# A change to a kernel

A Trainium2 kernel in Tile. Each change is traced through the code before it is run; then its result is given, and at the end why.

## The inputs

From the reference program:

~~~python
D_MODEL = 1024
BATCH = 1
SEQ = 512
DEPTH = 2
N_A = DEPTH // 2
N_B = DEPTH - N_A
RET_HEADS = 4
RET_QK_DIM = D_MODEL // RET_HEADS
RET_V_DIM = 2 * RET_QK_DIM
RET_V_TOTAL = RET_HEADS * RET_V_DIM
RET_CHUNK = 128
A_IN_WIDTH = 2 * D_MODEL + 2 * RET_V_TOTAL
SWA_HEAD_DIM = 64
SWA_Q_HEADS = D_MODEL // SWA_HEAD_DIM
SWA_KV_HEADS = SWA_Q_HEADS // 8
SWA_GROUP = SWA_Q_HEADS // SWA_KV_HEADS
SWA_Q_WIDTH = SWA_Q_HEADS * SWA_HEAD_DIM
KV_WIDTH = SWA_KV_HEADS * SWA_HEAD_DIM
WINDOW = 128
BLOCK = 128
REL_BUCKETS = 32
REL_MAX_DIST = 128
EPS = 1e-6
DEPTH_2 = 1
D_MIX = D_MODEL
MLA_HEADS = 4
MLA_NOPE = 128
MLA_ROPE = 64
MLA_QK = MLA_NOPE + MLA_ROPE
MLA_V = 128
MLA_Q_LORA = 384
MLA_KV_LORA = 256
DIFF_HEADS = 4
DIFF_DQK = 64
DIFF_DV = 2 * DIFF_DQK
IN_MLA = MLA_Q_LORA + MLA_KV_LORA + MLA_ROPE
IN_DIFF_Q = DIFF_HEADS * 2 * DIFF_DQK
IN_DIFF_V = DIFF_HEADS * DIFF_DV
IN_COLS = IN_MLA + 2 * IN_DIFF_Q + IN_DIFF_V
ROPE_THETA = 10000.0
Q_BLOCK = 128
RMS_EPS = 1e-6
def setup_inputs(seed=0):
    out = dict(first_inputs(seed))
    for name, value in second_inputs(seed + 1).items():
        if name != "x":
            out[name + "_2"] = value
    return out
def setup_inputs(seed=0):
    import zlib
    import numpy as np
    out = dict(_drawn_inputs(seed))
    spreads = {}
    factors = {'kv_norm_g': 8.0,
     'k_norm_g': 8.0,
     'b_norm_g': 8.0,
     'b_q_norm_g': 8.0,
     'b_sinks': 6.701,
     'ada_b_2': 4.533,
     'norm1_g_2': 8.0,
     'mla_q_lat_g_2': 22.472,
     'mla_w_q_up_2': 5.953,
     'mla_kv_lat_g_2': 24.598,
     'mla_w_kv_up_2': 3.583,
     'mla_q_g_2': 25.12,
     'mla_k_g_2': 8.0,
     'diff_q_g_2': 64.0,
     'diff_k_g_2': 64.0,
     'diff_lq1_2': 64.0,
     'diff_lk1_2': 64.0,
     'diff_lq2_2': 200.0,
     'diff_lk2_2': 8.0,
     'diff_subln_g_2': 200.0,
     'norm2_g_2': 8.0,
     'peer_w_q_2': 3.006,
     'peer_sub_keys_2': 3.026,
     'peer_u_2': 3.343,
     'peer_v_2': 3.0}
    for name, (base, spread) in spreads.items():
        noise = np.random.default_rng([zlib.crc32(name.encode()), seed]).standard_normal(out[name].shape)
        drawn = base * np.exp(spread * noise) if base else spread * noise
        out[name] = __import__('jax').numpy.asarray(drawn.astype(out[name].dtype))
    for name, factor in factors.items():
        out[name] = (out[name] * factor).astype(out[name].dtype)
    return out
~~~

## The kernel

This version passes the check below. Parts that the changes do not touch are left out, as marked.

~~~python
import itertools
import math
from contextlib import ExitStack
import numpy as np
import concourse.bass as bass
import concourse.tile as tile
from concourse import mybir
from concourse._compat import with_exitstack
from concourse.masks import make_identity
F32 = mybir.dt.float32
F32R = mybir.dt.float32r
BF16 = mybir.dt.bfloat16
I32 = mybir.dt.int32
U32 = mybir.dt.uint32
AF = mybir.ActivationFunctionType
OP = mybir.AluOpType
AX = mybir.AxisListType
P = 128
S = 512
NT = S // P
D = 1024
KT = D // P
ND = NT - 1
W2 = 2 * P
NEG = -1.0e30
EPS = 1e-6
def consts():
    f = np.float32
    out = {}
    ang = (1.0 / (f(10000.0) ** np.linspace(0.0, 1.0, 128, dtype=f))).astype(f)
    pos = np.arange(S, dtype=f)
    a = (pos[None, :] * ang[:, None]).astype(f).astype(np.float64)
    out["xcos"] = np.cos(a).astype(f)
    out["xsin"] = np.sin(a).astype(f)
    gam = 1.0 - 2.0 ** (-5.0 - np.arange(4, dtype=np.float64))
    diff = np.arange(S)[None, :] - np.arange(P)[:, None]
    dec = np.where(diff[:, None, :] >= 0, gam[None, :, None] ** np.maximum(diff, 0)[:, None, :], 0.0) / 16.0
    out["dec"] = dec.astype(f)
    half = 32
    inv = (1.0 / (f(10000.0) ** (np.arange(half, dtype=f) / f(half)))).astype(f)
    a = (np.arange(S, dtype=f)[:, None] * inv[None, :]).astype(f).astype(np.float64)
    out["rcos"] = np.cos(a).astype(f)
    out["rsin"] = np.sin(a).astype(f)
    d = np.arange(384) - 127
    dd = np.maximum(d, 0)
    big = 16 + (np.log(np.maximum(dd, 1).astype(f) / f(16)) / f(math.log(128 / 16)) * f(16)).astype(np.int32)
    bucket = np.where(dd < 16, dd, np.minimum(big, 31))
    oh = np.zeros((64, 384), f)
    ok = (d >= 0) & (d < 128)
    for u in range(384):
        if ok[u]:
            oh[bucket[u], u] = 1.0
        else:
# ... lines 54 to 60 stand in the diff
@with_exitstack
def tile_kernel(ctx: ExitStack, tc: tile.TileContext, I: dict, out: bass.AP):
    nc = tc.nc
    RIGHT = "right"
    cst = ctx.enter_context(tc.tile_pool(name="cst", bufs=1))
    xp = ctx.enter_context(tc.tile_pool(name="xp", bufs=1))
    sm = ctx.enter_context(tc.tile_pool(name="sm", bufs=4))
    dr = ctx.enter_context(tc.tile_pool(name="dr", bufs=1, space=bass.MemoryType.DRAM))
    ac = ctx.enter_context(ExitStack())
    wp = ac.enter_context(tc.tile_pool(name="wp", bufs=1))
    act = ac.enter_context(tc.tile_pool(name="act", bufs=1))
    ps_ = ctx.enter_context(ExitStack())
    pm_ = ctx.enter_context(ExitStack())
    ptp = ps_.enter_context(tc.tile_pool(name="ptp", bufs=2, space=bass.MemoryType.PSUM))
    pmm = pm_.enter_context(tc.tile_pool(name="pmm", bufs=3, space=bass.MemoryType.PSUM, side="right"))
    patt = ps_.enter_context(tc.tile_pool(name="patt", bufs=3, space=bass.MemoryType.PSUM))
    uid = [0]
    def nm(s):
        uid[0] += 1
        return f"{s}_{uid[0]}"
    def mm(o, l, r, a, b):
        return nc.tensor.matmul(o, l, r, start=a, stop=b).ins
    def tp(o, s):
        nc.tensor.transpose(o, s, ident)
    x_sb = cst.tile([P, NT, D], F32, name="x_sb")
# ... lines 86 to 100 left out
    def split(hi, lo, src, scale=None):
# ... lines 102 to 107 left out
    def wload(parts, nk, n, scale=None, pairs=False):
# ... lines 109 to 121 left out
        for k0, kn, raw in raws:
            for k2 in range(0, kn, kp):
# ... lines 124 to 127 left out
                src = raw[:, k2:k2 + k2n, :]
# ... lines 129 to 144 left out
        ps = pmm.tile([P, 512], F32, tag="mm", name=nm("mm"))
# ... lines 146 to 153 left out
        ps = pmm.tile([P, 512], F32, tag="mm", name=nm("mm"))
# ... lines 155 to 170 left out
        ps = ptp.tile([P, 4, P], F32, tag="tp", name=nm("tp"))
# ... lines 172 to 174 left out
    def to_T(src, n, th, tl, t, k0=0):
# ... lines 176 to 184 left out
    def junk(n=D):
        return act.tile([P, D], F32, tag="junk", name=nm("junk"), bufs=4)[:, :n]
# ... lines 187 to 190 left out
    def bcast_row(ap, n, tag, bufs=1, pool=None, eng=None):
# ... lines 192 to 219 left out
        ps = patt.tile([P, 512], F32, tag="att", name=nm("att"))
# ... lines 221 to 241 left out
    with ExitStack() as sa:
        pa = sa.enter_context(tc.tile_pool(name="pa", bufs=1))
# ... lines 244 to 247 left out
        ga = bcast_row(I["a_norm_g"][0], D, "rtmp", pool=pa, eng=nc.sync)
# ... lines 249 to 316 left out
            ps = patt.tile([P, 512], F32, tag="att", name=nm("att"))
# ... lines 318 to 362 left out
        def a_g(h):
            sg = pa.tile([P, NT, 512], F32, tag="sg", name=nm("sg"))
# ... lines 365 to 375 left out
                ps = patt.tile([P, 512], F32, tag="att", name=nm("att"))
# ... lines 377 to 393 left out
        for h in range(4):
# ... lines 395 to 406 left out
            sg = a_g(h)
# ... lines 408 to 411 left out
            for i in range(NT):
                ps = patt.tile([P, 512], F32, tag="att", name=nm("att"))
                for j in range(i + 1):
                    c = slice((i - j) * P, (i - j + 1) * P)
                    mm(ps, pl[j][:, c], vh[:, j, :], j == 0, False)
                    mm(ps, ph[j][:, c], vl[:, j, :], False, False)
                    mm(ps, ph[j][:, c], vh[:, j, :], False, j == i)
                ss = sm.tile([P, 8], F32, tag="ss", name=nm("ss"))
                nc.scalar.activation(junk(512), ps, AF.Square, accum_out=ss[:, 0:1])
                r = rstd(ss[:, 0:1], 1, 1.0 / 512)
                og = junk(512)
                nc.vector.scalar_tensor_tensor(og, ps, r[:, 0:1], sg[:, i, :], op0=OP.mult, op1=OP.mult)
# ... lines 424 to 426 left out
                for c in range(2):
                    ps = gemm_tok(oh, ol, wo[c], 512, 0)
                    xs = x_sb[:, i, c * 512:(c + 1) * 512]
                    nc.vector.tensor_tensor(xs, ps, xs, op=OP.add)
                if h == 3:
                    if i == 0:
                        xh, xl = new_xT()
                    else:
                        norm_b(i - 1, xh, xl)
        norm_b(NT - 1, xh, xl)
# ... lines 437 to 442 stand in the diff
        kT = [pb.tile([P, S], F32, name=f"skT{g}") for g in range(2)]
        vsb = pb.tile([P, NT, P], F32, name="vsb")
        for t in range(NT):
            ps = gemm_tok(xh, xl, ks, 256, t)
            sq = junk(128)
# ... lines 448 to 451 left out
            nc.scalar.copy(vsb[:, t, :], ps[:, 128:256])
            r = rstd(ss[:, 0:2], 2, 1.0 / 64)
            kn = junk(256).rearrange("p (g e d) -> p g e d", g=2, e=2)
            for g in range(2):
                nc.vector.tensor_scalar(kn[:, g], ps[:, g * 64:g * 64 + 64].unsqueeze(1).to_broadcast([P, 2, 64]),
                                        r[:, g:g + 1], None, op0=OP.mult)
            pt = transposes([kn[:, g].rearrange("p a b -> p (a b)") for g in range(2)])
            for g in range(2):
                nc.scalar.activation(kT[g][:, t * P:(t + 1) * P], pt[:, g, :], AF.Copy, scale=gqk[:, 0:1])
        def b_gate(g):
            sg = pb.tile([P, NT, 512], F32, tag="sgb", name=nm("sgb"), bufs=1)
            ks = wchunk([(Wb[:, D + g * 512:D + (g + 1) * 512], 0)], KT, 512, gbs)
            for t in range(NT):
                ps = gemm_tok(xh, xl, ks, 512, t)
                nc.scalar.activation(sg[:, t, :], ps, AF.Silu)
                yield sg
        def b_q(g):
            bt = pb.tile([P, 8, 256], F32, tag="bt", name=nm("bt"), bufs=1)
            nc.sync.dma_start(bt, bass.AP(tensor=e0.tensor, offset=e0.offset + g * 8 * 384,
                                          ap=[[1, P], [384, 8], [1, 256]]))
            qT = pb.tile([P, 4, S], F32, tag="sqT", name=nm("sqT"), bufs=1)
            ssp = patt.tile([P, NT, 8], F32, tag="att", name=nm("att"))
            ks = wchunk([(Wb[:, g * 512:(g + 1) * 512], 0)], KT, 512, gbs)
            for b in range(4):
                ps = gemm_T(xh, xl, ks, b * P)
                nc.scalar.copy(qT[:, b, :], ps)
                sq = pb.tile([P, 512], F32, tag="sq", name=nm("sq"), bufs=2)
# ... lines 479 to 487 left out
        def b_scores(g, t, hf, bt, qT, rq):
# ... lines 489 to 491 left out
            sc = pb.tile([P, 4, 256], F32, tag="sc", name=nm("sc"), bufs=4)
            pse = [patt.tile([P, 2, 256], F32, tag="att", name=nm("att")) for _ in range(2)]
# ... lines 494 to 507 left out
            ng = sm.tile([P, 4], F32, tag="n8", name=nm("n8"))
# ... lines 509 to 551 left out
        units = [(t, hf) for t in range(NT) for hf in range(2)]
        AH = 3
        for g in range(2):
            qs = b_q(g)
            sc, ogs, ohs = {}, {}, {}
            with tc.manual_schedule(engines={mybir.EngineType.PE}):
                gate = b_gate(g)
                next(gate)
                for n in range(AH):
                    sc[n] = b_scores(g, *units[n], *qs)
                    sg = next(gate)
# ... lines 563 to 568 left out
                        po = pmm.tile([P, 8, 64], F32, tag="mm", name=nm("po"))
# ... lines 570 to 580 left out
    with ExitStack() as sc_:
        pc = sc_.enter_context(tc.tile_pool(name="pc", bufs=1, reuse_waits="tile"))
# ... lines 583 to 591 left out
        pcf = first_.enter_context(tc.tile_pool(name="pcf", bufs=1, reuse_waits="tile"))
# ... lines 593 to 598 left out
        cg_ = ExitStack()
        pt_ = cg_.enter_context(tc.tile_pool(name="pt_", bufs=1, side=RIGHT, reuse_waits="tile"))
        tabs = {}
        def rope(dst, src, name, t, n):
            if name not in tabs:
# ... lines 604 to 606 left out
                sg_ = pt_.tile([P, NT, 64], F32, tag="sg" + which, name="sg_" + name)
# ... lines 608 to 614 left out
            cg, sg_ = tabs[name]
            tmp = junk(n * 64).rearrange("p (a b) -> p a b", b=64)
            def tb(x, a, b):
# ... lines 618 to 623 left out
        pq = pq_.enter_context(tc.tile_pool(name="pq", bufs=3, side=RIGHT, reuse_waits="tile"))
# ... lines 625 to 652 left out
            sp = patt.tile([P, NT, nb], F32, tag="att", name=nm("att"))
# ... lines 654 to 666 left out
        def q_up():
            for c in range(2):
                ks = wchunk([(I["mla_w_q_up_2"][0][:, c * 384:(c + 1) * 384], 0)], 3, 384, [gql[:, k:k + 1] for k in range(3)])
                for t in range(NT):
# ... lines 671 to 673 left out
                    nc.scalar.activation(q_.rearrange("p a b -> p (a b)"), ps[:, :384], AF.Copy, scale=rl[:, t:t + 1])
# ... lines 675 to 677 left out
                    nc.vector.tensor_reduce(ss[:, 0:2], sq[:, :, 0:128], axis=AX.X, op=OP.add)
                    nc.vector.tensor_reduce(ss[:, 2:4], sq[:, :, 128:192], axis=AX.X, op=OP.add)
# ... lines 680 to 682 left out
                    nc.vector.tensor_tensor(qn[:, 0:2, :], q_[:, :, 0:128], r[:, 0:2].unsqueeze(2).to_broadcast([P, 2, P]), op=OP.mult)
                    qp = q_[:, :, 128:192]
                    nc.vector.tensor_tensor(qp, qp, r[:, 2:4].unsqueeze(2).to_broadcast([P, 2, 64]), op=OP.mult)
# ... lines 686 to 688 left out
                    nc.scalar.copy(qnT[t // 2][:, 2 * c:2 * c + 2, tl], pt[:, 0:2])
                    nc.scalar.copy(qpT[t // 2][:, c, tl], pt[:, 2])
                    yield
        qu = q_up()
        for _ in range(3):
            next(qu)
        both = pc.tile([P, 4, S], F32R, tag="kdT", name="lkv")
        rk = latent("kv", 384, 2, both[:, 0:2, :], both[:, 2:4, :])
        for _ in qu:
            pass
        vm = pc.tile([P, NT, 4, P], F32, tag="vm", name="vm")
        knT = pc.tile([P, 4, S], F32, tag="knT", name="knT")
        def d_qk(name, c0, dst):
            ks = wchunk([(Wi[:, c0:c0 + 512], 0)], KT, 512)
            for t in range(NT):
                ps = gemm_tok(xh, xl, ks, 512, t)
                qn = normed(ps.rearrange("p (a b) -> p a b", b=64), 8)
                ro = (pq.tile([P, 512], F32, tag="ro", name=nm("ro"), bufs=2).rearrange("p (a b) -> p a b", b=64)
                      if name == "dq" else scr(512, 64))
                rope(ro, qn, name, t, 8)
                yield
# ... lines 710 to 716 stand in the diff
                yield
        dq = d_qk("dq", 704, lambda t: qdT[t // 2][:, :, t % 2 * P:t % 2 * P + P])
        for c in range(2):
            ks = wchunk([(I["mla_w_kv_up_2"][0][:, c * 512:(c + 1) * 512], 0)], 2, 512, [gkl[:, k:k + 1] for k in range(2)])
            for t in range(NT):
                ts = slice(t * P, (t + 1) * P)
                ps = gemm_tok(both[:, 0:2, :], both[:, 2:4, :], ks, 512, t)
                pv = ps.rearrange("p (h e d) -> p h e d", h=2, e=2)
                kr = scr(256, P)
                nc.scalar.activation(kr, pv[:, :, 0, :], AF.Copy, scale=rk[:, t:t + 1])
                nc.scalar.activation(vm[:, t, 2 * c:2 * c + 2, :], pv[:, :, 1, :], AF.Copy, scale=rk[:, t:t + 1])
# ... lines 728 to 730 left out
                nc.vector.tensor_reduce(ss[:, 0:2], sq, axis=AX.X, op=OP.add)
                r = rstd(ss[:, :2], 2, 1.0 / 128)
                nc.vector.tensor_tensor(kr, kr, r[:, 0:2].unsqueeze(2).to_broadcast([P, 2, P]), op=OP.mult)
                pt = transposes([kr[:, i, :] for i in range(2)])
                nc.scalar.activation(knT[:, 2 * c:2 * c + 2, ts], pt[:, :2], AF.Copy, scale=gn[:, 0:1])
                next(dq)
# ... lines 737 to 755 stand in the diff
        def c_scores(i, h):
            n = (i + 1) * P
            ts = slice(i * P, (i + 1) * P)
            qs = slice(i % 2 * P, i % 2 * P + P)
            if h < 4:
                rows = slice((h % 2) * 64, (h % 2) * 64 + 64)
                ps = patt.tile([P, 512], F32, tag="att", name=nm("att"))
                mm(ps[:, :n], qnT[i // 2][:, h, qs], knT[:, h, :n], True, False)
                mm(ps[:, :n], qpT[i // 2][rows, h // 2, qs], kpT[rows, :n], False, False)
                mm(ps[:, ts], identb, cmb, False, True)
                return smax(ps, n, qsc)
            pp = []
            for e in range(2):
                rows = slice(e * 64, e * 64 + 64)
                ps = patt.tile([P, 512], F32, tag="att", name=nm("att"))
                mm(ps[:, :n], qdT[i // 2][rows, h - 4, qs], kdT[rows, h - 4, :n], True, False)
                mm(ps[:, ts], identb, cmb, False, True)
                p, l = smax(ps, n, 0.125)
                nc.vector.reciprocal(l, l)
                pp.append((p, l))
            (p1, l1), (p2, l2) = pp
            nc.vector.tensor_tensor(l2, l2, nlam, op=OP.mult)
            nc.scalar.activation(p2[:, :n], p2[:, :n], AF.Copy, scale=l2)
            nc.vector.scalar_tensor_tensor(p1[:, :n], p1[:, :n], l1, p2[:, :n], op0=OP.mult, op1=OP.add)
            return p1, None
        def c_tr(i, p):
            pt = transposes([p[:, j * P:(j + 1) * P] for j in range(i + 1)])
            pT = pr2.tile([P, 4, P], F32, tag="pT", name=nm("pT"), bufs=2)
            nc.scalar.copy(pT[:, :i + 1], pt[:, :i + 1])
            return pT
        def c_pv(i, h, pT, po):
            for j in range(i + 1):
                v = vm[:, j, h, :] if h < 4 else vd[:, j, (h - 4) * P:(h - 3) * P]
                mm(po[:, h % 4, :], pT[:, j, :], v, j == 0, j == i)
        def c_end(i, h, po, rl4):
            mx = junk(512)
            y = mx.rearrange("p (a b) -> p a b", a=4)
            if h == 3:
                nc.vector.tensor_tensor(y, po, rl4.unsqueeze(2).to_broadcast([P, 4, P]), op=OP.mult)
            else:
                sy = 2.0 ** -40
                nc.scalar.activation(y, po, AF.Copy, scale=sy)
                yc = scr(512, P)
                nc.vector.tensor_scalar(yc, y, 2.0 ** 25, -(2.0 ** 25), op0=OP.min, op1=OP.max)
                nc.scalar.activation(yc, yc, AF.Square)
                ss = sm.tile([P, 8], F32, tag="ss", name=nm("ss"))
                nc.vector.tensor_reduce(ss[:, :4], yc, axis=AX.X, op=OP.add)
                mk = sm.tile([P, 4], F32, tag="mk", name=nm("mk"))
                nc.vector.tensor_scalar(mk, ss[:, :4], 2.0 ** 48, None, op0=OP.is_lt)
                r = rstd(ss[:, :4], 4, 1.0 / 128, EPS * sy * sy)
                nc.vector.tensor_tensor(mk, mk, r[:, :4], op=OP.mult)
                nc.vector.tensor_tensor(y, y, mk.unsqueeze(2).to_broadcast([P, 4, P]), op=OP.mult)
# ... lines 808 to 821 stand in the diff
                rls[i] = sm.tile([P, 4], F32, tag="r4", name=nm("r4"))
# ... lines 823 to 830 stand in the diff
                late.pop(n)()
        def top16(vals, idx, src, n, pool):
            w2 = pool.tile([P, P], F32, tag="tk", name=nm("tk"), bufs=2)[:, :n]
            nc.vector.max(vals[:, 0:8], src)
            nc.vector.max_index(idx[:, 0:8], vals[:, 0:8], src)
            nc.vector.match_replace(w2, vals[:, 0:8], src, -3.0e38)
            nc.vector.max(vals[:, 8:16], w2)
            nc.vector.max_index(idx[:, 8:16], vals[:, 8:16], w2)
        xd = dr.tile([2, P, D], F32, name="xd")
        h2 = x_sb[:, 0, :]
        svi = x_sb[:, 1, :].rearrange("p (x h a b) -> p x h a b", x=4, h=8, a=2)
# ... lines 842 to 848 stand in the diff
            for c in range(2):
                cs = slice(c * 512, (c + 1) * 512)
                ks = wchunk([(I["w_out_2"][0][:, cs], 0)], KT, 512, [None] * 4 + [gsub[:, 0:1]] * 4)
                for t in ts:
                    ps = gemm_tok(oh, ol, ks, 512, t)
                    tmp = junk(512)
                    nc.vector.tensor_tensor(tmp, ps, g1b[:, cs], op=OP.mult)
                    nc.vector.tensor_tensor(x_sb[:, t, cs], x_sb[:, t, cs], tmp, op=OP.add)
                    if c == 1:
# ... lines 858 to 860 left out
                        xn = h2 if t == 0 else junk()
                        nc.vector.scalar_tensor_tensor(xn, x_sb[:, t, :], r[:, 0:1], gsh[:, 0, :], op0=OP.mult, op1=OP.mult)
                        nc.vector.tensor_tensor(xn, xn, gsh[:, 1, :], op=OP.add)
                        xns.append(xn)
# ... lines 865 to 867 left out
        def r_scores(hp, ts, qT, sk, s, pool):
            ps = patt.tile([P, 2, P], F32, tag="att", name=nm("att"))
            for i in range(2):
                mm(ps[:, i, :], qT[:, i * P:(i + 1) * P], sk, True, True)
            nc.scalar.copy(s, ps)
            for i, t in enumerate(ts):
                top16(sv[t][:, hp // 2, hp % 2, :], si[t][:, hp // 2, hp % 2, :], s[:, i, :], P, pool)
        rq = {}
        def router(hp):
            pool = rq["pool"]
            if hp < 16:
                if hp % 4 == 0:
                    rq["sk", hp // 4] = pool.tile([P, 4, P], F32, tag="skT", name=nm("skT"), bufs=2)
                    nc.sync.dma_start(rq["sk", hp // 4], I["peer_sub_T"][:, hp:hp + 4, :])
                if hp % 2 == 0:
                    rq["ks"] = wchunk([(I["peer_w_q_2"][0][:, hp * P:(hp + 2) * P], 0)], KT, 256)
                ps = pmm.tile([P, 512], F32, tag="mm", name=nm("mm"))
                gemm_half(ps, oh, ol, rq["ks"], hp % 2 * P, 0)
                rq[hp] = pool.tile([P, W2], F32, tag="pqT", name=nm("pqT"), bufs=2)
                nc.scalar.copy(rq[hp], ps[:, :W2])
            if hp:
# ... lines 889 to 942 stand in the diff
    ac.close()
    pk = ctx.enter_context(tc.tile_pool(name="pk", bufs=1, side=RIGHT, reuse_waits="tile"))
    ei = pk.tile([P, P], I32, name="ei")
    gs0 = pk.tile([P, P], F32, name="gs0")
# ... lines 947 to 965 stand in the diff
    def hilo():
        return (wp.tile([P, D], F32R, tag="hi", name=nm("hi"), bufs=4),
                wp.tile([P, D], F32R, tag="lo", name=nm("lo"), bufs=4))
    uq = {}
    uraw = {}
    UO = list(range(LA, P)) + list(range(LA))
    def UL(j, eng):
        if j not in uraw:
            js = [UO[UO.index(j) + i] for i in range(2) if UO.index(j) + i < P]
            raw = raw8()
            if len(js) > 1 and js[1] == j + 1:
                nc.sync.dma_start(raw, I["peer_u_T"][j:j + 2].rearrange("a p f -> p a f"))
            else:
                for i, jj in enumerate(js):
                    nc.sync.dma_start(raw[:, i, :], I["peer_u_T"][jj])
            for i, jj in enumerate(js):
                uraw[jj] = raw[:, i, :]
        raw = uraw.pop(j)
        uh, ul = hilo()
        nc.scalar.copy(uh, raw)
        nh = 2 if eng is nc.gpsimd else 1
        for e in range(nh):
            es = slice(e * D // nh, (e + 1) * D // nh)
# ... lines 989 to 991 left out
    def UM(j):
        uh, ul = uq.pop(("hl", j))
        ps = ptp.tile([P, 512], F32, tag="tp", name=nm("pa"))
        for k in range(KT):
            mm(ps[:, :TD], ul[:, k, :], xh[:, k, P:], k == 0, False)
            mm(ps[:, :TD], uh[:, k, :], xl[:, k, P:], False, False)
            mm(ps[:, :TD], uh[:, k, :], xh[:, k, P:], False, k == KT - 1)
        if j >= LA:
            ga = gsp.tile([P, TD], F32, tag="gsp", name=nm("gsp"), bufs=2)
        else:
            ga = gap.tile([P, TD], F32, tag="ga", name=nm("ga"))
        nc.scalar.activation(ga, ps[:, :TD], AF.Gelu)
        if j >= LA:
            nc.sync.dma_start(Ad[j - LA], ga)
        else:
            uq[j] = ga
    pm_.close()
    ph = ctx.enter_context(tc.tile_pool(name="ph", bufs=1, space=bass.MemoryType.PSUM, side=RIGHT, reuse_waits="tile"))
    hy = ph.tile([P, D], F32, tag="hy", name="hy")
    for e in range(2):
        nc.scalar.copy(hy[:, e * 512:(e + 1) * 512], h2[:, e * 512:(e + 1) * 512])
    gr = ctx.enter_context(tc.tile_pool(name="gr", bufs=NGR, reuse_waits="tile"))
    gap = ctx.enter_context(tc.tile_pool(name="gap", bufs=LA + 1, reuse_waits="tile"))
    gsp_ = ctx.enter_context(ExitStack())
    gsp = gsp_.enter_context(tc.tile_pool(name="gsp", bufs=1, reuse_waits="tile"))
    pg_ = ctx.enter_context(ExitStack())
    pg = pg_.enter_context(tc.tile_pool(name="pg", bufs=1, reuse_waits="tile"))
    PAIRS = [(0, 1, 16), (1, 2, 8), (2, 3, 5), (3, 4, 4), (4, 5, 3), (5, 8, 2), (8, 16, 1)]
    def finalize(t):
        cand = pg.tile([P, 8, 50], F32, tag="cand", name=nm("cand"))
        c0 = 0
        for a0, a1, nb in PAIRS:
            n = (a1 - a0) * nb
            nc.vector.tensor_tensor(cand[:, :, c0:c0 + n].rearrange("p h (a b) -> p h a b", b=nb),
                                    sv[t][:, :, 0, a0:a1].unsqueeze(3).to_broadcast([P, 8, a1 - a0, nb]),
# ... lines 1027 to 1033 stand in the diff
            top16(g3[:, h, :], fp[:, h * 16:(h + 1) * 16], cand[:, h, :], 50, prs)
            yield
        mx = sm.tile([P, 8], F32, tag="m8", name=nm("m8"))
        nc.vector.tensor_copy(mx, g3[:, :, 0])
        nc.vector.tensor_tensor(g3, g3, mx.unsqueeze(2).to_broadcast([P, 8, 16]), op=OP.subtract)
        nc.scalar.activation(g3, g3, AF.Exp)
        l = sm.tile([P, 8], F32, tag="l8", name=nm("l8"))
        nc.vector.tensor_reduce(l, g3, axis=AX.X, op=OP.add)
        nc.vector.reciprocal(l, l)
        nc.vector.tensor_tensor(g3, g3, l.unsqueeze(2).to_broadcast([P, 8, 16]), op=OP.mult)
        yield
# ... lines 1045 to 1047 left out
        pos = pg.tile([P, P], F32, tag="pos", name=nm("pos"))
        nc.vector.tensor_copy(pos, fp)
# ... lines 1050 to 1052 left out
        d2 = pg.tile([P, 16], F32, tag="d2", name=nm("d2"))
        nc.vector.tensor_tensor(d2[:, 1:], io16[:, 1, 1:], io16[:, 1, :15], op=OP.subtract)
        nc.vector.tensor_scalar(d2[:, 0:1], d2[:, 1:2], 0.0, None, op0=OP.mult)
        nc.vector.scalar_tensor_tensor(dl, d2.unsqueeze(1).to_broadcast([P, 8, 16]), 128.0, dl, op0=OP.mult, op1=OP.add)
        yield
        def look(dst, key, ref, op, tab):
            for hf in range(2):
                e = pg.tile([P, D], F32, tag="lk", name=nm("lk"))
                e3 = e.rearrange("p (a b) -> p a b", b=16)
# ... lines 1062 to 1068 stand in the diff
        i1 = pg.tile([P, P], F32, tag="i1", name=nm("i1"))
        yield from look(i1, pos, io16[:, 1, :], OP.is_ge, dl)
        st = fp.bitcast(I32)
        nc.vector.tensor_copy(st, i1)
        nc.vector.tensor_scalar(st, st, 7, None, op0=OP.logical_shift_right)
        i2 = pg.tile([P, P], F32, tag="i2", name=nm("i2"))
        stf = i2
        nc.vector.tensor_copy(stf, st)
        nc.vector.scalar_tensor_tensor(i1, stf, -128.0, i1, op0=OP.mult, op1=OP.add)
        nc.vector.tensor_tensor(pos, pos, stf, op=OP.subtract)
        yield from look(i2, pos, io16[:, 0, :], OP.is_equal, sif[:, :, 1, :])
        if t == 0:
# ... lines 1081 to 1112 stand in the diff
        which, j = n // P, n % P
        nc.gpsimd.indirect_dma_start(out=r, out_offset=None, in_=I["peer_u_2" if which == 0 else "peer_v_2"][0],
                                     in_offset=bass.IndirectOffsetOnAxis(ap=ei[:, j:j + 1], axis=0))
        rows[n] = r
    def weigh(n):
        nonlocal hy
        r = rows.pop(n)
# ... lines 1120 to 1123 left out
        if j == 0:
            hy = ph.tile([P, D], F32, tag="hy", name="y0")
            nc.scalar.activation(acoef, acoef, AF.Gelu)
            nc.vector.tensor_tensor(acoef, acoef, gs0, op=OP.mult)
            nc.vector.tensor_scalar(hy, r, acoef[:, 0:1], None, op0=OP.mult)
        else:
            nc.vector.scalar_tensor_tensor(hy, r, acoef[:, j:j + 1], hy, op0=OP.mult, op1=OP.add)
    ng = 0
    todo = []
    def gathers(n, pool_ins=None, dve_ins=None):
        nonlocal ng, todo
        done = []
        with ExitStack() as es:
            if pool_ins is not None:
                es.enter_context(tc.issue_after(pool_ins))
            while ng < min(2 * P, int(n)):
                gather(ng)
                done.append(ng)
                ng += 1
        with ExitStack() as es:
            if dve_ins is not None:
                es.enter_context(tc.issue_after(dve_ins))
# ... lines 1146 to 1159 stand in the diff
                              I["peer_v_2"][0, j * P:(j + 2) * P, :].rearrange("(a p) d -> p a d", p=P))
    def V_prep(j):
        raw = vq["raw", j // 2][:, j % 2, :]
        vh, vl = hilo()
        nc.scalar.copy(vh, raw)
# ... lines 1165 to 1172 stand in the diff
        return ins.ins, split(ch, cl, ga)
    def V_mm(js, ts):
        for t in ts:
            tt = slice(t * P, (t + 1) * P)
            for hf in range(2):
                ds_ = slice(hf * 512, (hf + 1) * 512)
                for j in js:
                    vh, vl, ch, cl = vq[j]
                    mm(acc[t][hf], cl[:, tt], vh[:, ds_], j == 0, False)
                    mm(acc[t][hf], ch[:, tt], vl[:, ds_], False, False)
                    mm(acc[t][hf], ch[:, tt], vh[:, ds_], False, j == P - 1)
    NU = P
    nl = 0
    nu = 0
    def u_prep(eng):
        nonlocal nl
        if nl < NU:
            nl += 1
            return UL(UO[nl - 1], eng)
    def u_mm():
        nonlocal nu
# ... lines 1194 to 1199 stand in the diff
    def w_prep(hp):
        h, p = hp // 2, hp % 2
        if p == 0:
            wq[h] = raw8(256)
# ... lines 1204 to 1206 left out
        src = wq[h][:, :, p * P:(p + 1) * P]
        nc.scalar.copy(wh, src)
        for e in range(2):
            ks = slice(e * KT // 2, (e + 1) * KT // 2)
            (nc.gpsimd if hp % 2 else nc.vector).tensor_tensor(wl[:, ks], src[:, ks], wh[:, ks].bitcast(F32), op=OP.subtract)
        ws[hp] = [(wh[:, k, :], wl[:, k, :]) for k in range(KT)]
    def r_queries(hp):
        ps = patt.tile([P, 512], F32, tag="att", name=nm("att"))
        gemm_half(ps, xh, xl, ws.pop(hp), 0, 1)
        qTs[hp] = pp.tile([P, W2], F32, tag="pqT", name=nm("pqT"), bufs=2)
        nc.scalar.copy(qTs[hp], ps[:, W2:])
# ... lines 1218 to 1226 stand in the diff
        w_prep(1)
        f0 = finalize(0)
        r_queries(0)
        u_prep(nc.gpsimd)
        for hp in range(16):
# ... lines 1232 to 1235 left out
            r_scores(hp, (2, 3), qTs.pop(hp), skT[hp // 4][:, hp % 4, :],
                     pp.tile([P, 2, P], F32, tag="s", name=nm("s"), bufs=2), prs)
            if hp % 4 == 3 and hp < 15:
                sk_load(hp + 1)
# ... lines 1240 to 1289 stand in the diff
            u_prep(nc.gpsimd)
    gsp_.close()
    ps_.close()
    pacc = ctx.enter_context(tc.tile_pool(name="pacc", bufs=6, space=bass.MemoryType.PSUM, reuse_waits="tile"))
    acc = [[pacc.tile([P, 512], F32, tag="acc", name=nm("acc")) for _ in range(2)] for _ in range(ND)]
    def step(j):
        if j:
            V_load(j)
# ... lines 1298 to 1300 left out
        un = j + LA
        if un < P:
            uq[un] = gap.tile([P, TD], F32, tag="ga", name=nm("ga"))
            nc.scalar.dma_start(uq[un], Ad[un - LA])
        if j < P - 2:
# ... lines 1306 to 1312 stand in the diff
        for j in range(P):
            ins = step(j)
            gathers(NG1 + (2 * P - NG1) * (j + 1) / (P - TG), *ins)
        def finish_rows(t, srcs):
            y = raw8()
# ... lines 1318 to 1322 left out
            for hf in range(2):
                ds_ = slice(hf * 512, (hf + 1) * 512)
                nc.vector.tensor_tensor(y[:, ds_], srcs[hf], g2b[:, ds_], op=OP.mult)
                nc.vector.tensor_tensor(y[:, ds_], y[:, ds_], x[:, ds_], op=OP.add)
# ... lines 1327 to 1330 left out
        for t in range(ND):
# ... lines 1332 to 1338 left out
def layouts(inputs):
    u = np.asarray(inputs["peer_u_2"])[0].reshape(P, P, KT, P)
    return {
        "peer_u_T": u.transpose(0, 3, 2, 1).reshape(P, P, D),
        "peer_sub_T": np.asarray(inputs["peer_sub_keys_2"])[0].transpose(3, 0, 1, 2).reshape(P, 16, P),
        "ada_b_cols": np.asarray(inputs["ada_b_2"])[0].reshape(48, P).T,
# ... lines 1345 to 1360 left out
~~~

## The check

Each version is built for the chip and then run in the instruction-level simulator with its race detector on. The run must end, and the outputs must be finite and agree with the reference within bounds. A version can fail by a data race, a semaphore race, a deadlock, NaN or inf, wrong values, a read of memory that it has not written, or a refusal by the build. The simulator fills memory that was never written with NaN and refuses most reads of bytes that still belong to an earlier tile. Tile gives a tile its slot at its first write; tiles of one tag take their slots in the order in which the code first writes them, while other ready work may be reordered; a deadlock over slots is found when the kernel is built.

## Change 1, to the kernel above

~~~diff
--- before.py
+++ after.py
@@ -54,7 +54,7 @@
             oh[32, u] = NEG
     out["oneh"] = oh
     out["cmask"] = np.where(np.arange(P)[None, :] <= np.arange(P)[:, None], 0.0, NEG).astype(f)
-    out["iota"] = np.broadcast_to(np.arange(P, dtype=f), (P, P)).copy()
+    out["row"] = np.arange(P, dtype=f)[:, None].copy()
     starts = np.cumsum([0] + [16 // (a + 1) for a in range(15)])
     out["iota16"] = np.broadcast_to(np.stack([np.arange(16), starts]).astype(f), (P, 2, 16)).copy()
     return out
@@ -437,6 +437,13 @@
     with ExitStack() as sb:
         pb = sb.enter_context(tc.tile_pool(name="pb", bufs=1, reuse_waits="tile"))
         Wb = I["b_w_in"][0]
+        zero = pb.tile([P, P], F32, name="zero")
+        nc.gpsimd.memset(zero, 0.0)
+        Gd = {t: dr.tile([P * P * P, 1], F32, name=f"Gd{t}") for t in range(1, NT)}
+        for t in Gd:
+            for q in range(4):
+                nc.gpsimd.dma_start(Gd[t].rearrange("(p f) o -> p (f o)", p=P)[:, q * 4096:(q + 1) * 4096]
+                                    .rearrange("p (a b) -> p a b", b=P), zero.unsqueeze(1).to_broadcast([P, 32, P]))
         Wo = I["b_w_out"][0]
         gbs = [gb[:, k:k + 1] for k in range(KT)]
         ks = w_kv
@@ -710,7 +717,7 @@
                 def turn(t=t, rf=ro.rearrange("p a b -> p (a b)")):
                     pt = transposes([rf[:, i * P:(i + 1) * P] for i in range(4)])
                     nc.scalar.copy(dst(t), pt)
-                if name == "dk" and t >= NT - 2:
+                if name == "dk":
                     dk_late.append(turn)
                     continue
                 turn()
@@ -737,19 +744,14 @@
         kdT = pc.tile([P, 4, S], F32, tag="kdT", name="kdT")
         dk_late = []
         dk = d_qk("dk", 1216, lambda t: kdT[:, :, t * P:(t + 1) * P])
-        for _ in range(4):
-            next(dk)
         pq_.close()
         pr2 = cg_.enter_context(tc.tile_pool(name="pr2", bufs=1, side=RIGHT, reuse_waits="tile"))
         qsc = 192.0 ** -0.5
-        short_ = ExitStack()
-        long_ = ExitStack()
-        prp = short_.enter_context(tc.tile_pool(name="prs_", bufs=8, side=RIGHT, reuse_waits="tile"))
         def smax(ps, n, scale):
             m = sm.tile([P, 1], F32, tag="m1", name=nm("m1"))
             nc.vector.tensor_reduce(m, ps[:, :n], axis=AX.X, op=OP.max)
             nc.vector.tensor_scalar(m, m, -scale, None, op0=OP.mult)
-            p = prp.tile([P, S if n > W2 else W2], F32, tag="pr", name=nm("pr"))
+            p = pr2.tile([P, S], F32, tag="pr", name=nm("pr"), bufs=6)
             l = sm.tile([P, 1], F32, tag="l1", name=nm("l1"))
             nc.scalar.activation(p[:, :n], ps[:, :n], AF.Exp, bias=m, scale=scale, accum_out=l)
             return p, l
@@ -808,14 +810,19 @@
             return lambda: to_T(mx, 4, oh, ol, i, h // 4 * 4)
         AH = 3
         sc, pos, rls, late = {}, {}, {}, {}
-        first = [(i, 4 * k + h) for k in range(2) for h in range(4) for i in (0, 1)]
-        second = [(i, 4 * k + h) for k in range(2) for h in range(4) for i in (2, 3)]
-        def unit(units, n, ahead=True):
-            i, h = units[n]
-            p, l = sc.pop((i, h))
+        latent_ = [(i, h) for h in range(4) for i in (0, 1)]
+        mixed = [u for h in range(4) for u in ((0, 4 + h), (2, h))] + [(1, 4 + h) for h in range(4)]
+        second = [(3, h) for h in range(4)] + [(i, 4 + h) for i in (2, 3) for h in range(4)]
+        order = latent_ + mixed + second
+        def scores(n):
+            if n < len(order):
+                sc[n] = c_scores(*order[n])
+        def unit(n, ahead=True):
+            i, h = order[n]
+            p, l = sc.pop(n)
             pT = c_tr(i, p)
-            if ahead and n + AH < len(units):
-                sc[units[n + AH]] = c_scores(*units[n + AH])
+            if ahead:
+                scores(n + AH)
             if h % 4 == 0:
                 pos[i] = pmm.tile([P, 4, P], F32, tag="mm", name=nm("mm"))
             if h == 0:
@@ -823,8 +830,6 @@
             if h < 4:
                 nc.vector.reciprocal(rls[i][:, h:h + 1], l)
             c_pv(i, h, pT, pos[i])
-        def unit_end(units, n):
-            i, h = units[n]
             if h % 4 == 3:
                 late[n + (1 if h == 3 else 2)] = c_end(i, h, pos[i], rls.get(i))
             if n in late:
@@ -842,7 +847,7 @@
         sv = [svi[:, t] for t in range(2)]
         si = [svi[:, 2 + t].bitcast(U32) for t in range(2)]
         def w_out(ts, pool, fill):
-            g1b = pool.tile([P, D], F32, name=nm("g1b"))
+            g1b = junk()
             nc.sync.dma_start(g1b, modd[2].partition_broadcast(P))
             gsh = mod_gain(I["norm2_g_2"][0], 3, 4, pool.tile([P, 2 * D], F32, name=nm("gsh2")))
             xns = []
@@ -889,54 +894,51 @@
                 h = hp - 1
                 r_scores(h, (0, 1), rq.pop(h), rq["sk", h // 4][:, h % 4, :],
                          pool.tile([P, 2, P], F32, tag="s", name=nm("s"), bufs=2), pool)
+        S0 = len(latent_) + len(mixed)
         def fill_first():
-            for n in range(3):
-                unit(second, n)
-                unit_end(second, n)
+            for n in range(S0, S0 + 3):
+                unit(n)
         def fill_second():
             for hp in range(14, 17):
                 router(hp)
         with tc.manual_schedule(engines={mybir.EngineType.PE}):
             next(dk)
             for n in range(AH):
-                sc[first[n]] = c_scores(*first[n])
-            next(dk)
-            for n in range(len(first)):
-                unit(first, n)
-                if n in (1, 3):
+                scores(n)
+            for n in range(S0):
+                unit(n)
+                if n in (0, 2, 4):
+                    next(dk)
+                if n in (1, 3, 5, 6):
                     dk_late.pop(0)()
-                if n == 2:
+                if n == 5:
                     for _ in dk:
                         pass
                     oh, ol = new_xT()
-                unit_end(first, n)
-            short_.close()
             first_.close()
-            prp = long_.enter_context(tc.tile_pool(name="prl", bufs=5, side=RIGHT, reuse_waits="tile"))
-            for n in range(AH):
-                sc[second[n]] = c_scores(*second[n])
             for n in sorted(late):
                 late.pop(n)()
             with ExitStack() as es:
                 w_out((0, 1), es.enter_context(tc.tile_pool(name="pw0", bufs=1, reuse_waits="tile")), fill_first)
             pe_ = ExitStack()
             rq["pool"] = pe_.enter_context(tc.tile_pool(name="pe0", bufs=1, reuse_waits="tile"))
-            for n in range(3, len(second)):
-                unit(second, n)
-                router(n - 3)
-                unit_end(second, n)
-            long_.close()
-            router(13)
+            hp = 0
+            for n in range(S0 + 3, len(order)):
+                unit(n)
+                for _ in range(2 if n % 2 else 1):
+                    router(hp)
+                    hp += 1
+            cg_.close()
+            while hp < 14:
+                router(hp)
+                hp += 1
             for n in sorted(late):
                 late.pop(n)()
             with ExitStack() as es:
                 w_out((2, 3), es.enter_context(tc.tile_pool(name="pw1", bufs=1, side=RIGHT, reuse_waits="tile")), fill_second)
             pe_.close()
-        cg_.close()
         xh, xl = oh, ol
     TD = ND * P
-    TB = 32
-    NB = TD // TB
     LA = 14
     NGR = 4
     NSP = P - LA
@@ -947,19 +949,18 @@
     acoef = pk.tile([P, P], F32, name="acoef")
     pr_ = ctx.enter_context(ExitStack())
     pr = pr_.enter_context(tc.tile_pool(name="pr", bufs=1, side=RIGHT, reuse_waits="tile"))
-    iTa = pr.tile([P, 3 * ND * P], F32, name="iTa")
-    iT = [iTa[:, t * 3 * P:(t + 1) * 3 * P].rearrange("p (a b) -> p a b", a=3) for t in range(ND)]
-    io = pr.tile([P, P], F32, name="io")
+    sa_ = {t: pr.tile([P, P], I32, name=f"sa{t}") for t in range(1, NT)}
+    sg_ = {t: pr.tile([P, P], F32, name=f"sg{t}") for t in range(1, NT)}
+    row = pr.tile([P, 1], F32, name="row")
     prs_ = ctx.enter_context(ExitStack())
     prs = prs_.enter_context(tc.tile_pool(name="prs", bufs=1, side=RIGHT, reuse_waits="tile"))
     sv += [prs.tile([P, 8, 2, 16], F32, name=f"sv{t}") for t in (2, 3)]
     si += [prs.tile([P, 8, 2, 16], U32, name=f"si{t}") for t in (2, 3)]
     io16 = prs.tile([P, 2, 16], F32, name="io16")
     nc.scalar.dma_start(io16, I["iota16"])
-    nc.scalar.dma_start(io, I["iota"])
+    nc.scalar.dma_start(row, I["row"])
     wp = ctx.enter_context(tc.tile_pool(name="wp2", bufs=1, reuse_waits="tile"))
     act = wp
-    Gd = dr.tile([NB, P, P * TB], F32, name="Gd")
     Ad = dr.tile([NSP, P, TD], F32, name="Ad")
     def raw8(n=D):
         return wp.tile([P, 2 * D], F32, tag="raw", name=nm("raw"), bufs=4).rearrange("p (a b) -> p a b", b=n)
@@ -1027,7 +1028,7 @@
                                     sv[t][:, :, 1, 0:nb].unsqueeze(2).to_broadcast([P, 8, a1 - a0, nb]), op=OP.add)
             c0 += n
         yield
-        g = gs0 if t == 0 else pg.tile([P, P], F32, tag="g", name=nm("g"))
+        g = sg_[t] if t else gs0
         fp = pg.tile([P, P], U32, tag="fp", name=nm("fp"))
         g3 = g.rearrange("p (a b) -> p a b", a=8)
         for h in range(8):
@@ -1062,7 +1063,7 @@
                 nc.vector.tensor_tensor(e3, key[:, hf * 64:hf * 64 + 64].unsqueeze(2).to_broadcast([P, 64, 16]),
                                         ref.unsqueeze(1).to_broadcast([P, 64, 16]), op=op)
                 e4 = e.rearrange("p (h a b) -> p h a b", h=4, b=16)
-                (nc.vector if t == 1 else nc.gpsimd).tensor_tensor(e4, e4, tab[:, hf * 4:hf * 4 + 4, :].unsqueeze(2).to_broadcast([P, 4, 16, 16]),
+                (nc.vector if t else nc.gpsimd).tensor_tensor(e4, e4, tab[:, hf * 4:hf * 4 + 4, :].unsqueeze(2).to_broadcast([P, 4, 16, 16]),
                                         op=OP.mult)
                 yield
                 nc.vector.tensor_reduce(dst[:, hf * 64:hf * 64 + 64], e3, axis=AX.X, op=OP.add)
@@ -1081,32 +1082,12 @@
             nc.vector.scalar_tensor_tensor(i1, i1, 128.0, i2, op0=OP.mult, op1=OP.add)
             nc.vector.tensor_copy(ei, i1)
             return
-        for _ in range(3):
-            yield
-        ps = patt.tile([P, 4, P], F32, tag="att", name=nm("att"))
-        for i, src in enumerate((i2, i1, g)):
-            tp(ps[:, i, :], src)
-        nc.scalar.copy(iT[t - 1], ps[:, 0:3, :])
-    def one_hots(n):
-        src, tk = iT[n * 4 // P], n * 4 % P
-        LR = junk().rearrange("p (e t n) -> p e t n", e=2, t=4)
-        nc.vector.tensor_tensor(LR, io.unsqueeze(1).unsqueeze(1).to_broadcast([P, 2, 4, P]),
-                                src[:, 0:2, tk:tk + 4].unsqueeze(3).to_broadcast([P, 2, 4, P]), op=OP.is_equal)
-        for i in range(4):
-            nc.scalar.activation(LR[:, 1, i], LR[:, 1, i], AF.Copy, scale=src[:, 2, tk + i:tk + i + 1])
-        return LR
-    stg = []
-    def dense_gates(n, LR):
-        tb, q = n // (TB // 4), n % (TB // 4)
-        if q == 0:
-            stg[:] = [raw8(TB) for _ in range(2)]
-        ps = patt.tile([P, 4, P], F32, tag="att", name=nm("att"))
-        for i in range(4):
-            mm(ps[:, i, :], LR[:, 0, i, :], LR[:, 1, i, :], True, True)
-        for e in range(2):
-            nc.scalar.copy(stg[e][:, :, q * 4:q * 4 + 4], ps.rearrange("p t i -> p i t")[:, e * 64:e * 64 + 64, :])
-            if q == TB // 4 - 1:
-                nc.sync.dma_start(Gd[tb, :, e * 64 * TB:(e + 1) * 64 * TB], stg[e].rearrange("p i t -> p (i t)"))
+        nc.vector.scalar_tensor_tensor(pos, i2, 128.0, i1, op0=OP.mult, op1=OP.add)
+        nc.vector.tensor_scalar(pos, pos, 128.0, row[:, 0:1], op0=OP.mult, op1=OP.add)
+        nc.vector.tensor_copy(sa_[t], pos)
+    def scatter(t, j):
+        nc.gpsimd.indirect_dma_start(out=Gd[t], out_offset=bass.IndirectOffsetOnAxis(ap=sa_[t][:, j:j + 1], axis=0),
+                                     in_=sg_[t][:, j:j + 1], in_offset=None, compute_op=OP.add)
     rows = {}
     def gather(n):
         r = gr.tile([P, D], F32, tag="gr", name=nm("gr"))
@@ -1146,14 +1127,13 @@
             for n in todo:
                 weigh(n)
         todo = done
-    Gv = Gd.rearrange("b p f -> p b f")
+    Gv = {t: Gd[t].rearrange("(p f) o -> p (f o)", p=P) for t in Gd}
     vq = {}
-    def G_load(j, b0, b1):
-        nc.scalar.dma_start(vq["G", j // 4][:, b0:b1, :], Gv[:, b0:b1, j * TB:(j + 4) * TB])
     def V_load(j):
         if j % 4 == 0:
-            vq["G", j // 4] = pv.tile([P, NB, 4 * TB], F32, tag="G", name=nm("G"), bufs=2)
-            G_load(j, 0, NB if j else NB - 1)
+            vq["G", j // 4] = pv.tile([P, ND, 4 * P], F32, tag="G", name=nm("G"), bufs=2)
+            for t in range(ND):
+                nc.scalar.dma_start(vq["G", j // 4][:, t, :], Gv[t + 1][:, j * P:(j + 4) * P])
         if j % 2 == 0:
             vq["raw", j // 2] = raw8()
             nc.sync.dma_start(vq["raw", j // 2],
@@ -1165,8 +1145,8 @@
         ins = nc.vector.tensor_tensor(vl, raw, vh.bitcast(F32), op=OP.subtract)
         ga = uq.pop(j)
         c = j % 4
-        nc.vector.tensor_tensor(ga.rearrange("p (b t) -> p b t", b=NB), ga.rearrange("p (b t) -> p b t", b=NB),
-                                vq["G", j // 4][:, :, c * TB:(c + 1) * TB], op=OP.mult)
+        ga3 = ga.rearrange("p (b t) -> p b t", b=ND)
+        nc.vector.tensor_tensor(ga3, ga3, vq["G", j // 4][:, :, c * P:(c + 1) * P], op=OP.mult)
         ch = pv.tile([P, TD], F32R, tag="ch", name=nm("ch"), bufs=2)
         cl = pv.tile([P, TD], F32R, tag="cl", name=nm("cl"), bufs=2)
         vq[j] = vh, vl, ch, cl
@@ -1194,6 +1174,7 @@
         if nu < nl:
             UM(UO[nu])
             nu += 1
+    pv = None
     pp_ = ExitStack()
     pp = pp_.enter_context(tc.tile_pool(name="pp", bufs=1, side=RIGHT, reuse_waits="tile"))
     wq, ws, qTs, skT = {}, {}, {}, {}
@@ -1218,9 +1199,18 @@
     def sk_load(hp):
         skT[hp // 4] = pp.tile([P, 4, P], F32, tag="skT", name=nm("skT"), bufs=1)
         nc.sync.dma_start(skT[hp // 4], I["peer_sub_T"][:, hp:hp + 4, :])
-    UE = 8
-    NQ = TD // 4
-    QB, AQ, NG1 = 30, 4, 150
+    UE = 6
+    NG1, SL = 140, 106
+    ns = {t: 0 for t in range(1, NT)}
+    ready = []
+    def scatters(n):
+        for _ in range(n):
+            left = [t for t in ready if ns[t] < P]
+            if not left:
+                return
+            t = min(left, key=lambda t: ns[t])
+            scatter(t, ns[t])
+            ns[t] += 1
     with tc.manual_schedule(engines={mybir.EngineType.PE, mybir.EngineType.DVE}):
         sk_load(0)
         w_prep(0)
@@ -1240,50 +1230,30 @@
             next(f0, None)
             if hp % 2:
                 u_mm()
-                u_prep(nc.gpsimd if hp % 4 == 1 else nc.vector)
+                u_prep(nc.gpsimd)
         for _ in f0:
             pass
         pp_.close()
-        f1 = finalize(1)
-        for _ in range(2):
-            u_prep(nc.gpsimd)
-        for k in range(9):
-            next(f1, None)
-            next(f1, None)
-            gathers(k)
+        u_prep(nc.gpsimd)
+        u_prep(nc.vector)
+        fq = [finalize(t) for t in range(1, NT)]
+        g0, u0 = ng, nu
+        while nu < NU - UE:
+            k = nu - u0
             u_mm()
-            u_prep(nc.vector if k % 3 == 2 else nc.gpsimd)
-        for _ in f1:
-            pass
-        lr = {n: one_hots(n) for n in range(AQ)}
-        fq = itertools.chain(finalize(2), finalize(3))
-        NF, nf = 15 + 3, 0
-        u0 = nu
-        g0 = ng
-        for n in range(NQ):
-            if n + AQ < NQ:
-                if (n + AQ) * 4 % P == 0:
-                    while nf < (n + AQ) * 4 // P * NF + 1:
-                        next(fq, 0)
-                        nf += 1
-                lr[n + AQ] = one_hots(n + AQ)
-            want = n * NF / QB
-            while nf < want and nf < 2 * NF + 3:
-                next(fq, 0)
-                nf += 1
-            while (NU - UE - u0) * (n + 1) // NQ > nu - u0:
-                u_mm()
-                u_prep(nc.vector if nl % 2 else nc.gpsimd)
-            gathers(g0 + (NG1 - g0) * (n + 1) / NQ)
-            if n == NQ - 2:
-                for _ in fq:
-                    pass
+            u_prep(nc.gpsimd if fq and k % 2 else nc.vector)
+            if fq and next(fq[0], 0) == 0:
+                fq.pop(0)
+                ready.append(NT - 1 - len(fq))
+            gathers(g0 + (NG1 - g0) * (k + 1) / (NU - UE - u0))
+            todo_ = sum(P - ns[t] for t in ns)
+            scatters(-(-todo_ // max(1, SL - k)) if len(ready) > 1 else 2)
+            if not fq and pv is None:
                 pg_.close()
                 prs_.close()
                 pv = ctx.enter_context(tc.tile_pool(name="pv", bufs=1, side=RIGHT, reuse_waits="tile"))
-                V_load(0)
-            dense_gates(n, lr.pop(n))
-        G_load(0, NB - 1, NB)
+        scatters(3 * P)
+        V_load(0)
         v0 = V_prep(0)
         while nu < NU:
             u_mm()
@@ -1306,7 +1276,7 @@
             V_mm([j], range(ND))
             del vq[j]
         return pool, dve
-    g2b = junk()
+    g2b = pv.tile([P, D], F32, name="g2b")
     nc.sync.dma_start(g2b, modd[5].partition_broadcast(P))
     TG = 5
     with tc.manual_schedule(engines={mybir.EngineType.PE}):
~~~

### Trace

1. The hunks in order:
 - consts: `iota` [P,P] goes; `row` [P,1] comes.
 - pb: an SBUF tile `zero`, three DRAM tiles `Gd[1..3]` of [2097152,1], and Pool-queue DMAs that fill them with zero.
 - d_qk: every "dk" turn is now deferred into `dk_late`, not only those with t >= 2.
 - C setup: the four early `next(dk)` go; `pr` becomes one tag in pr2, [P,512], bufs=6.
 - `unit`: the lists `first` and `second` with their own counters become one `order` under one counter n; `unit_end` is folded into `unit`. It touches `sc`, `pos` (PSUM tag mm), `rls` and `late`.
 - w_out: `g1b` comes from `junk`.
 - C driver: new places for `next(dk)`, `dk_late.pop`, `new_xT`, the fills and the router calls.
 - Peer setup: `sa_`, `sg_` and `row` replace `iTa` and `io`.
 - finalize: a flat index is built; `scatter` is an indirect DMA with add.
 - V_load and V_prep: new `Gv` and a G tile [P,3,512].
 - Driver: scatters are interleaved with u_mm; `g2b` moves to pv.

2. Zero fill. `Gd[t].rearrange("(p f) o -> p (f o)", p=P)` is [128,16384]. Four pieces of 4096 columns, seen as [P,32,128], meet `zero` broadcast to [P,32,P]. The last piece ends at 16384. Every byte is written, and the source is memset first. Shapes close.

3. Scatter index. `pos = i2*128 + i1`, then `pos*128 + row`; the maximum is 2097151, below 2^24, so fp32 and the I32 copy are exact. Could one DMA repeat a destination? The Trainium skill's DMA page says that duplicates within one scatter lose addends. Each partition adds its own `row`, so the 128 indices of a column j differ. Repeats of an expert for one token fall into different j, hence different DMAs on the same tile `Gd[t]`. The same page requires a semaphore wait between such accumulates; Tile tracks write-after-write on `Gd[t]` and generates it.

4. G layout. The old code gave partition i2, column `i1*TB + t`. The new address i2*16384 + i1*128 + token, read by `Gv[t + 1][:, j * P:(j + 4) * P]`, gives partition i2 and columns (j%4)*128 + token. V_prep takes `c * P:(c + 1) * P` over b=3, matching ga's [3,128]. At j=124 the slice ends at 16384. This closes.

5. dk generator. A deferred turn does `continue`, so each t gives one yield. The first `next(dk)` computes t=0. n=0: turn0 appended, t=1 computed. n=1: turn0 runs. n=2: turn1 appended, t=2. n=3: turn1 runs. n=4: turn2 appended, t=3. n=5: turn2 runs, and draining appends turn3. n=6: turn3 runs. No pop meets an empty list. Does a score read kdT too early? The first diff unit is (0,4) at index 8, scored at n=5; it reads `kdT[..., :128]`, which turn0 wrote at n=1. Closed.

6. PSUM tag mm, three slots, PE in code order. pos[0] and pos[1] are held from units 0 and 1 to units 6 and 7; the dk gemms use the third slot in turn, each freed by engines other than PE. In units 8 to 15, pos[0] and pos[2] are held. No cycle shows.

7. Slots of `pr`. At unit n the probabilities of n to n+3 are held, plus the second of a diff pair: at most 5 of 6. For `l1`, four slots: at unit 9, l of 9, l of 11 and two of index 12 make 4, and the reciprocals do not wait on PE work behind them. Closed.

8. The `late` dictionary, by hand. The order is:
 - 0..7: (0,0),(1,0),(0,1),(1,1),(0,2),(1,2),(0,3),(1,3)
 - 8..15: (0,4),(2,0),(0,5),(2,1),(0,6),(2,2),(0,7),(2,3)
 - 16..19: (1,4)..(1,7)
 - 20..23: (3,0)..(3,3); 24..27: (2,4)..(2,7); 28..31: (3,4)..(3,7)

 The line is `late[n + (1 if h == 3 else 2)] = c_end(i, h, pos[i], rls.get(i))`.
 - n=6, (0,3): key 7, popped at 7.
 - n=7, (1,3): key 8, popped at 8.
 - n=14, (0,7): key 16.
 - n=15, (2,3): key 15+1 = 16.

 Are both kept? A dictionary holds one value per key, and `if n in late` at n=15 tests 15, not 16. So the assignment at n=15 replaces the lambda of (0,7) before anything calls it. At n=16 only the turn of (2,3) runs.
 - n=19, (1,7): key 21, flushed by `sorted(late)`. n=23: 24. n=27: 29. n=31: 33, flushed. No other keys coincide.

9. Did the old lists have this collision? `first` had (0,3),(1,3) at 6,7, giving keys 7,8, and (0,7),(1,7) at 14,15, giving keys 16,17. An h=3 unit never directly followed an h=7 unit. The collision is new and comes from interleaving (0,4+h) with (2,h).

10. What the lost lambda did: `to_T(mx, 4, oh, ol, i, h // 4 * 4)` with i=0, k0=4. It is the write of oh and ol, k = 4..7, token columns 0..127. The other calls cover k 0..3 for i=0, and other token blocks for i=1,2,3. No other printed line writes that block; `oh, ol = new_xT()` at n=5 only makes the tiles.

11. Who reads it? After S0 the driver calls `w_out((0, 1), ...)`, with `ks = wchunk(..., KT, 512, ...)` and `gemm_tok(oh, ol, ks, 512, t)` for t=0. The weight has KT=8 row blocks, with four gains None and four gsub, so k runs over 0..7 and includes 4..7 for tokens 0..127. Those bytes were never written in this oh and ol. The body of new_xT is left out, so whether the slot held an earlier xT or other act tiles cannot be told; either way the read is of bytes this tile never wrote. Old bytes are refused outright; fresh ones are NaN. Both are unwritten reads.

12. Remaining places. `g1b = junk()` keeps one junk slot of four through both passes over c in w_out; the left-out lines of w_out prevent a full count, but `tmp` is freed by DVE alone. Router calls: n=23..31 give 2 for odd n (five) and 1 for even n (four), 14 in all, hp 0..13; fill_second then does 14..16. finalize: `ready.append(NT - 1 - len(fq))` gives 1, 2, 3 as fq shrinks from 2 to 0. `pv = None` resets the name that the kv loop had bound to a PSUM view, so the pool opens once. The pr pool shrinks: three index and three gate tiles of 512 B against 4.5 KiB and io.

13. Weighing. The key collision at 16 is fixed by Python at trace time, on every schedule, and its first consumer is w_out's gemm for t=0, well before any scatter or gate load. Nothing printed shows a build refusal or cycle ahead of it. The forecast is a read of the part of oh/ol that the dropped transpose should have written.

Verdict before the run: it reads memory that it has not written, or goes out of bounds (chance of passing: 3 in 100).

### Result

The version read memory that it had not written, or went out of bounds.

~~~text
RuntimeError: Attempt to read data for sbuf tensor xTl_1395_7035 (id: 1085) accessed memory that's potentially conflicting with
  - xTl_1002_5296 (line 183, id: 760)
~~~

## Trying a fix

Steps 8 to 11 found this: the turns of (0,7) and (2,3) share key 16 in `late`. The message's reader, `xTl_1395_7035`, fits the new `ol`. The older tile there is `xTl_1002_5296`, to which line 183, in `new_xT`, belongs. Distinct keys repair it; one delay for every n gives them.

~~~diff
--- before.py
+++ after.py
@@ -832,5 +832,5 @@
             c_pv(i, h, pT, pos[i])
             if h % 4 == 3:
-                late[n + (1 if h == 3 else 2)] = c_end(i, h, pos[i], rls.get(i))
+                late[n + 1] = c_end(i, h, pos[i], rls.get(i))
             if n in late:
                 late.pop(n)()
~~~

Keys become 7, 8, 15, 16, 20, 24, 28 and 32, so all eight turns run; 20 and 32 are flushed before the `w_out` that reads them. At unit 15 two `junk` tiles wait for a transpose, out of four, and each waits only on earlier PE work. The failing version was built, so slots mostly fit. The main risk is a fault that this one hid, in the scatters with add or the gate layout, neither of which the run had shown to work. Chance of passing: 77 in 100.

The patched version passed the check.

The pass confirms that distinct keys remove the unwritten read in the simulator; the patched version was not run on a chip. The patch cures the fault. It gives up one unit of slack between `c_end` and the transposes for the units with h=7 at 14 and 27; the turns of those at 19 and 31 are flushed at the same place as before. The scatters, the `Gd` layout and the slots passed with it, but no run tested them alone. That the reader is the new `ol` rested on the left-out `new_xT`.

## Why change 1 failed

The deciding rule comes from the code: a Python dictionary keeps one value per key, and an assignment to a pending key drops its callback without an error. In the earlier kernel `first` placed (0,7) and (1,7) at 14 and 15, so their keys were 16 and 17. By the code, a chip would multiply stale bytes into tokens 0..127 and give wrong values. Chip: not run.

The trace in hindsight. Steps 8 to 11 decided it. Step 7's `l1` count of 4 at unit 9 recounts, but it is not the peak: unit 5 has l of 5, 6, 7 and two of index 8, five against four slots. Its clause that the reciprocals do not wait on PE work behind them carries that case, and the patched version keeps the same order there. Step 11 left open what the slot held, since `new_xT` is left out; the message shows an earlier xTl tile. The pass also settles the doubts about the scatters, the `Gd` layout, the slots and `g1b`, for the simulator alone. Step 12's `w_out` count rested on left-out lines.

To carry over. When two work lists with deferred callbacks are merged under one counter, compute every callback key by hand and check that no two pending ones coincide, since a plain dictionary silently drops the first. Then trace which tile block the dropped call would have written.
